# A change to a kernel

A Trainium2 kernel in Tile. Each change is traced through the code before it is run; then its result is given, and at the end why.

## The inputs

From the reference program:

~~~python
D_MODEL = 1024
BATCH = 1
SEQ = 2048
DEPTH = 1
MIX_WIDTH = D_MODEL
CONV_WIDTH = MIX_WIDTH // 2
SGU_WIDTH = MIX_WIDTH - CONV_WIDTH
HEAD_DIM = 64
CONV_HEADS = CONV_WIDTH // HEAD_DIM
SGU_HEADS = SGU_WIDTH // HEAD_DIM
CONV_K = 3
CHUNK = 128
IN_COLS = 3 * CONV_WIDTH + 2 * SGU_WIDTH
D_FF = ((8 * D_MODEL // 3 + 255) // 256) * 256
N_MOD = 6
EPS = 1e-6
kernel_name = "hybrid_shortconv_chunked_sgu_adaln"
_first_inputs = setup_inputs
_narrow_inputs = setup_inputs
_drawn_inputs = setup_inputs
def setup_inputs(seed: int = 0) -> dict:
    key = jax.random.key(seed)
    ks = jax.random.split(key, 20)
    f32 = jnp.float32
    nrm = lambda k, shape, scale: jax.random.normal(k, shape, f32) * scale
    gain = lambda k, shape: 1.0 + 0.02 * jax.random.normal(k, shape, f32)
    return {
        "x": nrm(ks[0], (BATCH, SEQ, D_MODEL), 1.0),
        "c": nrm(ks[1], (BATCH, D_MODEL), 1.0),
        "w_mod": nrm(ks[2], (DEPTH, D_MODEL, N_MOD * D_MODEL), D_MODEL ** -0.5),
        "b_mod": nrm(ks[3], (DEPTH, N_MOD * D_MODEL), 0.01),
        "norm_mix": gain(ks[4], (DEPTH, D_MODEL)),
        "w_in": nrm(ks[5], (DEPTH, D_MODEL, IN_COLS), D_MODEL ** -0.5),
        "conv_w": nrm(ks[6], (DEPTH, CONV_K, CONV_WIDTH), CONV_K ** -0.5),
        "v_norm": gain(ks[7], (DEPTH, SGU_WIDTH)),
        "w_s": nrm(ks[8], (DEPTH, SGU_HEADS, CHUNK, CHUNK), CHUNK ** -0.5),
        "b_s": gain(ks[9], (DEPTH, SGU_HEADS, CHUNK)),
        "out_norm_a": gain(ks[10], (DEPTH, CONV_WIDTH)),
        "out_norm_b": gain(ks[11], (DEPTH, SGU_WIDTH)),
        "w_out": nrm(ks[12], (DEPTH, MIX_WIDTH, D_MODEL), MIX_WIDTH ** -0.5),
        "norm_ffn": gain(ks[13], (DEPTH, D_MODEL)),
        "w_up": nrm(ks[14], (DEPTH, D_MODEL, 2 * D_FF), D_MODEL ** -0.5),
        "w_down": nrm(ks[15], (DEPTH, D_FF, D_MODEL), D_FF ** -0.5),
        "norm_final": gain(ks[16], (D_MODEL,)),
    }
def setup_inputs(seed=0):
    import zlib
    import numpy as np
    out = dict(_first_inputs(seed))
    spreads = {}
    factors = {'b_mod': 3.433,
     'norm_mix': 3.884,
     'v_norm': 8.0,
     'b_s': 8.0,
     'out_norm_a': 7.032,
     'out_norm_b': 7.067,
     'norm_ffn': 4.388,
     'norm_final': 2.906}
    for name, (base, spread) in spreads.items():
        noise = np.random.default_rng([zlib.crc32(name.encode()), seed]).standard_normal(out[name].shape)
        drawn = base * np.exp(spread * noise) if base else spread * noise
        out[name] = __import__('jax').numpy.asarray(drawn.astype(out[name].dtype))
    for name, factor in factors.items():
        out[name] = (out[name] * factor).astype(out[name].dtype)
    return out
def setup_inputs(seed=0):
    out = dict(_narrow_inputs(seed))
    wider = {'v_norm': 6.12, 'b_s': 4.27, 'out_norm_a': 3.33, 'out_norm_b': 3.36, 'norm_final': 3.24}
    for name, times in wider.items():
        mean = out[name].mean()
        out[name] = (mean + times * (out[name] - mean)).astype(out[name].dtype)
    return out
def setup_inputs(seed=0):
    import zlib
    import numpy as np
    out = dict(_drawn_inputs(seed))
    spreads = {}
    factors = {}
    for name, (base, spread) in spreads.items():
        noise = np.random.default_rng([zlib.crc32(name.encode()), seed]).standard_normal(out[name].shape)
        drawn = base * np.exp(spread * noise) if base else spread * noise
        out[name] = __import__('jax').numpy.asarray(drawn.astype(out[name].dtype))
    for name, factor in factors.items():
        out[name] = (out[name] * factor).astype(out[name].dtype)
    return out
~~~

## The kernel

This version passes the check below.

~~~python
from contextlib import ExitStack, nullcontext
import concourse.bass as bass
import concourse.tile as tile
from concourse import mybir
from concourse.masks import make_identity
from concourse._compat import with_exitstack
F32 = mybir.dt.float32
F32R = mybir.dt.float32r
AF = mybir.ActivationFunctionType
ALU = mybir.AluOpType
P = 128
S = 2048
D = 1024
CW = 512
FF = 2816
HD = 64
NH = 8
Q = 512
NQ = S // Q
NB = 2
QB = NQ // NB
KT = D // P
CT = CW // P
NJ = FF // P
NPR = NJ // 2
EPS = 1e-6
HS = 0.375 ** 0.2
V_NMIX, V_NFFN, V_NFIN, V_ONA, V_ONB, V_CW, V_BMOD, V_BS = 0, 8, 16, 24, 28, 32, 44, 92
NVEC = 100
U_CONV, U_V, U_U, U_OUT, U_FF = 0, 12, 16, 20, 28
NU = U_FF + 3 * NJ
LEFT = {"P1": "A11", "P2": "A12", "P3": "S4", "P4": "A22", "P5": "S1", "P6": "S2", "P7": "S3"}
RIGHT = {"P1": "B11", "P2": "B21", "P3": "B22", "P4": "T4", "P5": "T1", "P6": "T2", "P7": "T3"}
RIGHTS = tuple(RIGHT.values())
@with_exitstack
def trunk_kernel(
    ctx: ExitStack,
    tc: tile.TileContext,
    xT: bass.AP,
    crow: bass.AP,
    wpair: bass.AP,
    wmodT: bass.AP,
    vecs: bass.AP,
    vnorm: bass.AP,
    wsT: bass.AP,
    wts: bass.AP,
    outT: bass.AP,
):
    nc = tc.nc
    const = ctx.enter_context(tc.tile_pool(name="const", bufs=1))
    pool = ctx.enter_context(tc.tile_pool(name="pool", bufs=1))
    psum = ctx.enter_context(tc.tile_pool(name="psum", bufs=8, space=bass.MemoryType.PSUM))
    gd = [{n: tc.dram_tile([P, NB, Q], F32, name=f"gd_{p}_{n}") for n in RIGHTS} for p in range(NPR)]
    sd = [tc.dram_tile([P, 4, 512], F32, name=f"sd_{p}") for p in range(NPR)]
    hd = [{n: tc.dram_tile([P, 4, Q], F32, name=f"hd_{b}_{n}") for n in RIGHTS} for b in range(NB)]
    xd = [[tc.dram_tile([P, 4, Q], F32, name=f"xd_{b}_{k}") for k in range(4)] for b in range(NB)]
    rd = [[tc.dram_tile([P, Q], F32, name=f"rd_{b}_{i}") for i in range(QB)] for b in range(NB)]
    def ps_tile(name):
        return psum.tile([P, Q], F32, tag="ps", name=name)
    def panel(name, shape, dt=F32R):
        return pool.tile(shape, dt, tag="panel", name=name, bufs=14)
    def xslot(name, shape, dt=F32):
        return pool.tile(shape, dt, tag="x", name=name, bufs=4)
    def wslot(name):
        return pool.tile([P, 2, 512], F32R, tag="w", name=name, bufs=6)
    def rawslot(name):
        return pool.tile([P, 1024], F32, tag="raw", name=name, bufs=4)
    def tmx(name):
        return pool.tile([P, Q + 2], F32, tag="t", name=name, bufs=17)
    def tmp(name):
        return tmx(name)[:, :Q]
    vec = const.tile([P, NVEC], F32, name="vec")
    ident = const.tile([P, P], F32, name="ident")
    ones_r = {n: const.tile([P, P], F32R, name=f"ones_{n}") for n in (D, CW)}
    for n, ones in ones_r.items():
        nc.vector.memset(ident, 1.0 / n)
        nc.vector.tensor_copy(ones, ident)
    ones_d = ones_r[D].bitcast(F32)
    eps_t = const.tile([P, 1], F32, name="eps_t")
    nc.vector.memset(eps_t, EPS * HS ** -2)
    make_identity(nc, ident)
    mod = const.tile([P, 48], F32, name="mod")
    gain = const.tile([P, 2, KT], F32, name="gain")
    halo = const.tile([P, CT, 2], F32, name="halo")
    nc.vector.memset(halo, 0.0)
    vn_b = const.tile([P, CW], F32, name="vn_b")
    def vcol(i):
        return vec[:, i:i + 1]
    def gcol(dt):
        return mod[:, 40 + dt:41 + dt]
    def rsqrt_into(r, ms, n):
        nc.scalar.activation(r, ms, AF.Abs_reciprocal_sqrt, bias=eps_t, scale=HS ** -2)
        y = tmp("y")[:, :n]
        a = tmp("a")[:, :n]
        nc.vector.tensor_mul(y, r, r)
        nc.vector.scalar_tensor_tensor(out=y, in0=ms, scalar=EPS, in1=y, op0=ALU.add, op1=ALU.mult)
        nc.vector.scalar_tensor_tensor(
            out=a, in0=y, scalar=-10.0 / 3.0 * HS ** 2, in1=y, op0=ALU.add, op1=ALU.mult
        )
        nc.vector.scalar_tensor_tensor(out=r, in0=a, scalar=5.0 * HS ** 4, in1=r, op0=ALU.add, op1=ALU.mult)
    def square_into(acc, src, first, add=None):
        if first:
            square = nc.scalar.activation(acc, src, AF.Square)
        else:
            sq = tmp("sq")[:, :src.shape[-1]]
            square = nc.scalar.activation(sq, src, AF.Square)
            (add or nc.vector).tensor_add(acc, acc, sq)
        return square.ins
    def rms_finish(ms, n, name):
        r = tmp(f"R_{name}")[:, :n]
        rsqrt_into(r, ms, n)
        return r
    def rms_sum(sums, name, add=None):
        total = sums[0]
        for t in sums[1:]:
            (add or nc.gpsimd).tensor_add(total, total, t)
        hi, lo = [pool.tile([P, Q + 2], F32R, tag="t", name=f"{k}_{name}", bufs=17)[:, :Q] for k in ("hi", "lo")]
        nc.scalar.copy(hi, total)
        nc.vector.tensor_sub(lo, total, hi.bitcast(F32))
        return hi, lo
    def rms_rows(halves, n, name):
        ms = ps_tile(f"ms_{name}")
        for k, h in enumerate(halves):
            nc.tensor.matmul(ms, ones_r[n], h, start=k == 0, stop=k == 1)
        return rms_finish(ms, Q, name)
    def split(dst, src, sub=None):
        nc.scalar.copy(dst[:, 0, :], src)
        (sub or nc.vector).tensor_sub(dst[:, 1, :], src, dst[:, 0, :].bitcast(F32))
    last = {}
    def load_raw(u, name):
        raw = rawslot(f"raw_{name}")
        last["load"] = nc.sync.dma_start(raw, wts[u]).ins
        return raw
    def halves(u, name, slot=None):
        raw = load_raw(u, name)
        out = []
        for k in range(2):
            w = (slot or wslot)(f"w_{name}_{k}")
            split(w, raw[:, k * 512:k * 512 + 512])
            out.append(w)
        return out
    def mm3(ps, l_hi, l_lo, r_hi, r_lo, start, stop, onto=False):
        nc.tensor.matmul(ps, l_hi, r_hi, start=start, stop=False, skip_group_check=onto)
        nc.tensor.matmul(ps, l_hi, r_lo, start=False, stop=False, skip_group_check=onto)
        nc.tensor.matmul(ps, l_lo, r_hi, start=False, stop=stop, skip_group_check=onto)
    def project(ps, ws, hq, kts=range(KT)):
        for kt in kts:
            w = ws[kt // 4]
            ksl = slice(kt % 4 * P, kt % 4 * P + P)
            mm3(ps, w[:, 0, ksl], w[:, 1, ksl], hq[kt][:, 0, :], hq[kt][:, 1, :], kt == 0, kt == KT - 1)
    cw = xslot("cw", [P, 2, D])
    cb = cw[:, 0, :]
    def add_bias(t):
        nc.vector.tensor_add(mod[:, t:t + 1], mod[:, t:t + 1], vcol(V_BMOD + t))
    def modulation(t, w):
        nc.vector.scalar_tensor_tensor(
            out=w, in0=w, scalar=1.0, in1=cb, op0=ALU.mult, op1=ALU.mult, accum_out=mod[:, t:t + 1]
        )
        add_bias(t)
    def gains(i, g0, kt):
        nc.vector.scalar_tensor_tensor(
            out=gain[:, i, kt:kt + 1], in0=mod[:, 24 * i + 8 + kt:24 * i + 9 + kt], scalar=1.0,
            in1=vcol(g0 + kt), op0=ALU.add, op1=ALU.mult,
        )
    todo = list(range(16, 48))
    def more_modulation(n):
        for _ in range(min(n, len(todo))):
            t = todo.pop(0)
            raw = rawslot(f"wm_{t}")
            nc.sync.dma_start(raw, wmodT[t - 16])
            modulation(t, raw)
            if 32 <= t < 40:
                gains(1, V_NFFN, t - 32)
    def scaled(dst, src, r, i, kt):
        nc.vector.scalar_tensor_tensor(
            out=dst, in0=src, scalar=gain[:, i, kt:kt + 1], in1=r, op0=ALU.mult, op1=ALU.mult
        )
    def shifted(h, u, i, kt):
        sh = mod[:, 24 * i + kt:24 * i + kt + 1]
        nc.scalar.activation(h[:, 0, :], u, AF.Identity, bias=sh)
        nc.vector.scalar_tensor_tensor(
            out=h[:, 1, :], in0=u, scalar=sh, in1=h[:, 0, :].bitcast(F32), op0=ALU.add, op1=ALU.subtract
        )
    def load_x(q):
        xs = []
        for kt in range(KT):
            xt = tmx(f"xin_{q}_{kt}")[:, :Q]
            nc.sync.dma_start(xt, xT[q, :, kt, :])
            xs.append(xt)
        return xs
    def x_squares(q, xs, add=None):
        acc = tmp(f"acc_sx_{q}")
        for kt in range(KT):
            square_into(acc, xs[kt], kt == 0, add)
        return acc
    def hi_lo_views(name, n):
        out = []
        for k in range(n // 2):
            t = panel(f"{name}_{k}", [P, 2, 2, Q])
            out += [t[:, 0], t[:, 1]]
        return out
    class Inputs:
        def __init__(self, q):
            self.q, self.h, self.t = q, [], None
        def add(self, src, r, kt, busy=False):
            if kt % 2 == 0:
                self.t = panel(f"h_{self.q}_{kt}", [P, 2, 2, Q])
            h = self.t[:, kt % 2]
            if busy:
                nc.gpsimd.tensor_mul(src, src, r)
                nc.scalar.activation(src, src, AF.Identity, bias=mod[:, kt:kt + 1], scale=gain[:, 0, kt:kt + 1])
                split(h, src)
            else:
                u = tmp(f"u_{self.q}_{kt}")
                scaled(u, src, r, 0, kt)
                shifted(h, u, 0, kt)
            self.h.append(h)
            return h
    class Conv:
        def __init__(self, b):
            self.b = b
            self.ya = None
            self.begun = set()
        def gate(self, ct, i, cg, hc, bg):
            b = self.b
            if self.ya is None:
                self.ya = [xslot(f"ya_{b}_{k}", [P, 4, Q]) for k in range(QB)]
                self.acc = [tmp(f"acc_sa_{b}_{k}") for k in range(QB)]
            cgs = tmp(f"cg_{b}_{ct}_{i}")
            nc.scalar.copy(cgs, cg)
            z = tmx(f"z_{b}_{ct}_{i}")
            nc.vector.tensor_copy(z[:, 0:2], halo[:, ct, :])
            nc.vector.tensor_mul(z[:, 2:], hc, cgs)
            nc.vector.tensor_copy(halo[:, ct, :], z[:, Q:Q + 2])
            t = tmp(f"cv_{b}_{ct}_{i}")
            nc.scalar.mul(t, z[:, 0:Q], vcol(V_CW + ct))
            for k in (1, 2):
                nc.vector.scalar_tensor_tensor(
                    out=t, in0=z[:, k:k + Q], scalar=vcol(V_CW + 4 * k + ct), in1=t,
                    op0=ALU.mult, op1=ALU.add,
                )
            y = self.ya[i][:, ct, :]
            nc.vector.tensor_mul(y, bg, t)
            square_into(self.acc[i], y, i not in self.begun)
            self.begun.add(i)
        def total(self):
            self.sums = [rms_sum([acc], f"a{self.b}_{i}") for i, acc in enumerate(self.acc)]
        def normalise(self, i):
            r = rms_rows(self.sums[i], CW, f"a{self.b}_{i}")
            for ct in range(CT):
                nc.vector.tensor_mul(self.ya[i][:, ct, :], self.ya[i][:, ct, :], r)
        def split(self, i):
            views = hi_lo_views(f"ya_{self.b}_{i}", CT)
            for ct in range(CT):
                scaled_split(views[ct], self.ya[i][:, ct, :], vcol(V_ONA + ct))
            return views
    def scaled_split(h, src, col):
        nc.scalar.mul(h[:, 0, :], src, col)
        nc.vector.scalar_tensor_tensor(
            out=h[:, 1, :], in0=src, scalar=col, in1=h[:, 0, :].bitcast(F32), op0=ALU.mult, op1=ALU.subtract
        )
    def token_rms(t, name):
        n = Q // P
        ms = pool.tile([P, n], F32, tag="ms", name=f"ms_{name}", bufs=1)
        for c in range(n):
            sq = tmp(f"sq_{name}")
            nc.scalar.activation(sq, t[:, c, :], AF.Square, accum_out=ms[:, c:c + 1])
        nc.vector.tensor_scalar_mul(ms, ms, 1.0 / CW)
        r = pool.tile([P, n], F32, tag="rt", name=f"rt_{name}", bufs=2)
        rsqrt_into(r, ms, n)
        return r
    def token_major(u0, hqs, outs, name, after=lambda kt: None):
        pss = [[ps_tile(f"{name}_{i}_{c}") for c in range(Q // P)] for i in range(len(hqs))]
        for kt in range(KT):
            if kt % 2 == 0:
                ws = halves(u0 + kt // 2, f"{name}_{kt // 2}")
            w = ws[kt % 2]
            for i, hq in enumerate(hqs):
                for c in range(Q // P):
                    csl = slice(c * P, c * P + P)
                    mm3(pss[i][c], hq[kt][:, 0, csl], hq[kt][:, 1, csl], w[:, 0, :], w[:, 1, :],
                        kt == 0, kt == KT - 1)
            after(kt)
        for i, out in enumerate(outs):
            for c in range(Q // P):
                nc.scalar.activation(out[:, c, :], pss[i][c], AF.Gelu_apprx_tanh)
    def spatial_gate(u, vn, ws_sb, name):
        for hp in range(NH // 2):
            ps = ps_tile(f"mx_{name}_{hp}").rearrange("p (h c d) -> p h c d", h=2, d=HD)
            for k in range(2):
                h = 2 * hp + k
                dsl = slice(h * HD, h * HD + HD)
                nc.tensor.matmul(ps[:, k], ws_sb[:, h * P:h * P + P], vn[:, :, dsl], start=True, stop=True)
            for k in range(2):
                h = 2 * hp + k
                dsl = slice(h * HD, h * HD + HD)
                nc.vector.scalar_tensor_tensor(
                    out=u[:, :, dsl], in0=ps[:, k], scalar=vcol(V_BS + h), in1=u[:, :, dsl],
                    op0=ALU.add, op1=ALU.mult,
                )
        r = token_rms(u, f"y_{name}")
        for c in range(Q // P):
            nc.vector.tensor_scalar_mul(u[:, c, :], u[:, c, :], r[:, c:c + 1])
    def channel_major(y, name):
        out = hi_lo_views(f"yb_{name}", CT)
        for ct in range(CT):
            ps = ps_tile(f"tr_{name}_{ct}")
            for c in range(Q // P):
                csl = slice(c * P, c * P + P)
                nc.tensor.transpose(ps[:, csl], y[:, c, ct * P:ct * P + P], ident)
            scaled_split(out[ct], ps, vcol(V_ONB + ct))
        return out
    def spatial_weights(dst):
        nc.sync.dma_start(dst.rearrange("p (h i) -> p h i", h=NH), wsT)
        nc.gpsimd.affine_select(
            out=dst.rearrange("p (h i) -> p h i", h=NH), in_=dst.rearrange("p (h i) -> p h i", h=NH),
            compare_op=ALU.is_ge, fill=0.0, base=0, pattern=[[0, NH], [1, P]], channel_multiplier=-1,
        )
    def mixer(b, hT, conv, ws_sb, step):
        vn = [panel(f"v_{b}_{i}", [P, 4, Q], F32) for i in range(QB)]
        conv.total()
        token_major(U_V, hT, vn, f"v{b}", lambda kt: (more_modulation(2), step()))
        for i in range(QB):
            conv.normalise(i)
        for i, v in enumerate(vn):
            r = token_rms(v, f"v{b}_{i}")
            for c in range(Q // P):
                nc.vector.scalar_tensor_tensor(
                    out=v[:, c, :], in0=v[:, c, :], scalar=r[:, c:c + 1], in1=vn_b, op0=ALU.mult, op1=ALU.mult
                )
        us = [panel(f"u_{b}_{i}", [P, 4, Q], F32) for i in range(QB)]
        y = []
        token_major(U_U, hT[:1], us[:1], f"u{b}_0", lambda kt: (more_modulation(1), step()))
        spatial_gate(us[0], vn[0], ws_sb, f"{b}_0")
        y.append(conv.split(0))
        def after(kt):
            step()
            if kt == 5:
                y[0] += channel_major(us[0], f"{b}_0")
        token_major(U_U, hT[1:], us[1:], f"u{b}_1", after)
        spatial_gate(us[1], vn[1], ws_sb, f"{b}_1")
        y.append(conv.split(1))
        return y, lambda: channel_major(us[1], f"{b}_1")
    def out_proj(b, y, late, step):
        xt = [xslot(f"x1_{b}_{k}", [P, 2, 2, Q]) for k in range(4)]
        for k in range(4):
            for d in range(2):
                nc.sync.dma_start(xt[k][:, d], xT[QB * b:QB * b + QB, :, 2 * k + d, :].rearrange("q p c -> p q c"))
        x1 = [xt[dt // 2][:, dt % 2] for dt in range(KT)]
        for i in range(QB):
            acc = tmp(f"s1_{b}_{i}")
            for dt in range(KT):
                ws = halves(U_OUT + dt, f"o{b}_{i}_{dt}")
                ps = ps_tile(f"o{b}_{i}_{dt}")
                project(ps, ws, y[i])
                x = x1[dt][:, i]
                nc.vector.scalar_tensor_tensor(
                    out=x, in0=ps, scalar=mod[:, 16 + dt:17 + dt], in1=x, op0=ALU.mult, op1=ALU.add
                )
                nc.sync.dma_start(xd[b][dt // 2][:, 2 * (dt % 2) + i, :], x)
                if dt < KT - 1:
                    square_into(acc, x, dt == 0)
                else:
                    sq = tmp("sq")
                    nc.scalar.activation(sq, x, AF.Square)
                if (i, dt) == (0, 1):
                    y[1] += late()
                step()
            late_rms.append((b, i, rms_sum([acc, sq], f"1{b}_{i}")))
    late_rms = []
    def finish_rms():
        for b, i, sums in late_rms:
            r = rms_rows(sums, D, f"1{b}_{i}")
            nc.sync.dma_start(rd[b][i], r)
        late_rms.clear()
    class Late:
        def __init__(self):
            self.stores = []
        def put(self, dst, t):
            self.stores.append((dst, t))
        def flush(self):
            with tc.issue_after(last["load"]):
                for dst, t in self.stores:
                    nc.sync.dma_start(dst, t)
            self.stores = []
    def ffn_inputs(b):
        late = Late()
        def put(name, kt, t):
            late.put(hd[b][name][:, kt, :], t)
        def get(i, kt):
            t = tmp(f"b_{b}_{i}_{kt}")
            nc.sync.dma_start(t, xd[b][kt // 2][:, 2 * (kt % 2) + i, :])
            return t
        def scale(i, t):
            nc.gpsimd.tensor_mul(t, t, rs[i])
        def shift(kt, t):
            nc.scalar.activation(
                t, t, AF.Identity, bias=mod[:, 24 + kt:25 + kt], scale=gain[:, 1, kt:kt + 1]
            )
        rs = [tmp(f"r_{b}_{i}") for i in range(QB)]
        for i in range(QB):
            nc.sync.dma_start(rs[i], rd[b][i])
        yield
        for kt in range(4):
            late.flush()
            b11, t1 = get(0, kt), get(1, kt)
            yield
            scale(0, b11)
            scale(1, t1)
            yield
            shift(kt, b11)
            shift(kt, t1)
            put("B11", kt, b11)
            t2 = get(1, kt + 4)
            yield
            late.flush()
            nc.gpsimd.tensor_sub(t1, t1, b11)
            put("T1", kt, t1)
            scale(1, t2)
            yield
            late.flush()
            shift(kt + 4, t2)
            put("B22", kt, t2)
            b21 = get(0, kt + 4)
            yield
            late.flush()
            scale(0, b21)
            yield
            shift(kt + 4, b21)
            put("B21", kt, b21)
            nc.gpsimd.tensor_sub(t2, t2, t1)
            put("T2", kt, t2)
            yield
            late.flush()
            nc.gpsimd.tensor_sub(b11, t2, b11)
            put("T3", kt, b11)
            yield
            late.flush()
            nc.gpsimd.tensor_sub(b21, b21, t2)
            put("T4", kt, b21)
            yield
        late.flush()
    def down_sums():
        late = Late()
        def get(p, name):
            t = tmp(f"{name}_d{p}")
            u = U_FF + 3 * (2 * p + int(name[2]) - 1) + 2
            nc.sync.dma_start(t, wts[u][:, 512 * (int(name[1]) - 1):][:, :512])
            return t
        def put(p, name, t):
            late.put(sd[p][:, ("S2", "S1", "S4", "S3").index(name), :], t)
        for p in range(NPR):
            a21, a22, a11 = [get(p, n) for n in ("A21", "A22", "A11")]
            nc.gpsimd.tensor_add(a21, a21, a22)
            put(p, "S1", a21)
            nc.gpsimd.tensor_sub(a11, a21, a11)
            put(p, "S2", a11)
            yield
            late.flush()
            nc.gpsimd.tensor_sub(a22, a22, a11)
            put(p, "S3", a22)
            a12 = get(p, "A12")
            nc.gpsimd.tensor_sub(a12, a12, a11)
            put(p, "S4", a12)
            yield
            late.flush()
    ORDER_UP = ("P1", "P5", "P6", "P2", "P7", "P3", "P4")
    BACKGROUND_0, BACKGROUND_1 = (1, 2, 4, 5), (2, 5)
    ORDER_DOWN = ("P1", "P6", "P7", "P4", "P5", "P3", "P2")
    class Panel:
        def __init__(self, b):
            self.b, self.t = b, {}
        def load(self, name):
            self.raw = []
            for kt in range(4):
                raw = tmp(f"raw_{name}_{self.b}_{kt}")
                nc.sync.dma_start(raw, hd[self.b][name][:, kt, :])
                self.raw.append(raw)
        def split(self, name):
            self.t[name] = hi_lo_views(f"{name}_{self.b}", 4)
            for kt in range(4):
                split(self.t[name][kt], self.raw[kt])
        def steps(self):
            for p in ORDER_UP:
                self.load(RIGHT[p])
                yield
                self.split(RIGHT[p])
                yield
    class Up:
        def __init__(self, b, j, t):
            self.b, self.j, self.t = b, j, t
            self.w, self.ps = {}, {}
            self.rg, self.ru = [load_raw(U_FF + 3 * j + k, f"gu{b}_{j}_{k}") for k in range(2)]
            self.sx = {}
        def put(self, name, src):
            if name[0] == "A":
                self.w[name] = wslot(f"{name}_{self.b}_{self.j}")
            else:
                k = "S1S2S3S4".index(name) // 4
                if k not in self.sx:
                    self.sx[k] = xslot(f"ws_{self.b}_{self.j}_{k}", [P, 2, 2, 512], F32R)
                self.w[name] = self.sx[k][:, int(name[1]) % 2]
            split(self.w[name], src)
        def weights(self, p):
            a11, a12, a21, a22 = self.rg[:, :512], self.rg[:, 512:], self.ru[:, :512], self.ru[:, 512:]
            if p == "P1":
                self.put("A11", a11)
                nc.gpsimd.tensor_add(a21, a21, a22)
                nc.gpsimd.tensor_sub(a11, a21, a11)
            elif p == "P5":
                self.put("S1", a21)
                nc.gpsimd.tensor_sub(a21, a22, a11)
            elif p == "P6":
                self.put("S2", a11)
            elif p == "P2":
                self.put("A12", a12)
                nc.gpsimd.tensor_sub(a12, a12, a11)
            elif p == "P7":
                self.put("S3", a21)
            elif p == "P3":
                self.put("S4", a12)
            else:
                self.put("A22", a22)
        def product(self, p):
            n = f"{self.b}_{self.j}"
            bank = {"P5": "d", "P3": "d", "P2": "e"}.get(p, "a")
            first = p in ("P1", "P5", "P2")
            if first:
                self.ps[bank] = ps_tile(f"gu{n}_{bank}")
            ps = self.ps[bank]
            w, t = self.w[LEFT[p]], self.t[RIGHT[p]]
            for kt in range(4):
                ksl = slice(kt * P, kt * P + P)
                mm3(ps, w[:, 0, ksl], w[:, 1, ksl], t[kt][:, 0, :], t[kt][:, 1, :],
                    first and kt == 0, kt == 3, not first)
            return getattr(self, "after_" + p)()
        def copy(self, name, bank):
            t = tmp(f"{name}_{self.b}_{self.j}")
            return t, nc.scalar.copy(t, self.ps[bank]).ins
        def after_P1(self):
            self.s, ins = self.copy("s", "a")
            return ins
        def after_P5(self):
            self.c22, ins = self.copy("c22", "d")
            return ins
        def after_P6(self):
            self.u, ins = self.copy("u", "a")
            return ins
        def after_P2(self):
            nc.vector.tensor_add(self.s, self.ps["e"], self.s)
            return nc.scalar.activation(self.s, self.s, AF.Silu).ins
        def after_P7(self):
            return nc.vector.tensor_add(self.c22, self.ps["a"], self.c22).ins
        def after_P3(self):
            nc.vector.tensor_add(self.u, self.ps["d"], self.u)
            nc.scalar.activation(self.u, self.u, AF.Silu)
            return nc.vector.tensor_mul(self.c22, self.c22, self.u).ins
        def after_P4(self):
            return nc.vector.tensor_mul(self.s, self.ps["a"], self.s).ins
    class Pair:
        def __init__(self, b, p, t):
            self.b, self.p = b, p
            self.us = [Up(b, 2 * p + k, t) for k in range(2)]
        def weights(self, prod):
            for u in self.us:
                u.weights(prod)
        def product(self, prod):
            for u in self.us:
                ins = u.product(prod)
            return ins
        def put(self, name, g):
            nc.sync.dma_start(gd[self.p][name][:, self.b, :], g)
        def sums(self):
            (b11, t1), (b21, b22) = [(u.s, u.c22) for u in self.us]
            nc.gpsimd.tensor_sub(t1, t1, b11)
            self.t2 = tmp(f"t2_{self.b}_{self.p}")
            nc.gpsimd.tensor_sub(self.t2, b22, t1)
        def stores(self):
            (b11, t1), (b21, b22) = [(u.s, u.c22) for u in self.us]
            for name, g in (("B11", b11), ("B21", b21), ("B22", b22), ("T1", t1), ("T2", self.t2)):
                self.put(name, g)
            nc.gpsimd.tensor_sub(b11, self.t2, b11)
            nc.gpsimd.tensor_sub(b21, b21, self.t2)
        def last_stores(self):
            self.put("T3", self.us[0].s)
            self.put("T4", self.us[1].s)
    def ups(panels, begin, backgrounds):
        todo = [(b, p) for b in range(NB) for p in range(NPR)]
        pair, before = begin, None
        for n, (b, p) in enumerate(todo):
            after = Pair(*todo[n + 1], panels[todo[n + 1][0]].t) if n + 1 < len(todo) else None
            bg = backgrounds[b]
            due = pair.due
            for k, prod in enumerate(ORDER_UP):
                ins = pair.product(prod)
                with tc.issue_after(ins):
                    if k == 0 and due:
                        pair.weights(due)
                    if k and after:
                        after.weights(ORDER_UP[k - 1])
                if p == NPR - 1 and b + 1 < NB:
                    if k:
                        panels[b + 1].split(RIGHT[ORDER_UP[k - 1]])
                    panels[b + 1].load(RIGHT[prod])
                elif p == 0 and b and k == 0:
                    panels[b].split(RIGHT[ORDER_UP[-1]])
                if before:
                    if k == 0:
                        before.sums()
                    if k == 3:
                        with tc.issue_after(last["load"]):
                            before.stores()
                    if k == 5:
                        with tc.issue_after(last["load"]):
                            before.last_stores()
                if k in (BACKGROUND_0, BACKGROUND_1)[b]:
                    next(bg, None)
            if after:
                after.due = ORDER_UP[-1]
            if p == NPR - 1:
                for _ in bg:
                    pass
            before, pair = pair, after
        return before
    def down(last_pair):
        x, ps = [[] for _ in range(NB)], {}
        fs = [Finish(b, x[b]) for b in range(NB)]
        def left(prod, p):
            w = wslot(f"{LEFT[prod]}_d{p}")
            name = LEFT[prod]
            if name[0] == "A":
                src = wts[U_FF + 3 * (2 * p + int(name[2]) - 1) + 2][:, 512 * (int(name[1]) - 1):][:, :512]
            else:
                src = sd[p][:, ("S2", "S1", "S4", "S3").index(name), :]
            raw = tmp(f"raw_{name}_d{p}")
            last["load"] = nc.sync.dma_start(raw, src).ins
            split(w, raw)
            return w
        def right(prod, p):
            t = panel(f"{RIGHT[prod]}_d{p}", [P, 2, NB * Q])
            raw = rawslot(f"raw_{RIGHT[prod]}_d{p}")
            nc.sync.dma_start(raw, gd[p][RIGHT[prod]].rearrange("p b q -> p (b q)"))
            split(t, raw)
            return [t[:, :, b * Q:b * Q + Q] for b in range(NB)]
        def products(prod, p, b, w, t, first, ss=range(4)):
            for s in ss:
                ssl = slice(s * P, s * P + P)
                mm3(ps[b, s], w[:, 0, ssl], w[:, 1, ssl], t[:, 0, :], t[:, 1, :],
                    first and p == 0, p == NPR - 1, not first)
        def update(b, s, hi, i):
            dt = s + 4 * hi
            nc.vector.scalar_tensor_tensor(
                out=x[b][dt][:, i], in0=ps[b, s], scalar=gcol(dt), in1=x[b][dt][:, i], op0=ALU.mult, op1=ALU.add
            )
        lands = {"P1": (0, 0), "P6": (0, 1), "P7": (1, 1), "P4": (1, 0), "P5": (1, 1), "P3": (0, 1)}
        early = {("P1", p): (left("P1", p), right("P1", p)) for p in range(3)}
        last_pair.sums()
        last_pair.stores()
        last_pair.last_stores()
        for prod in ORDER_DOWN[:-1]:
            first = prod in ("P1", "P5")
            if first:
                for b in range(NB):
                    for s in range(4):
                        ps[b, s] = ps_tile(f"d_{prod}_{b}_{s}")
            for p in range(NPR):
                w, t = early.pop((prod, p), None) or (left(prod, p), right(prod, p))
                for b in range(NB):
                    products(prod, p, b, w, t[b], first)
                if prod == "P1" and 2 <= p < 10:
                    b, k = (p - 2) % 2, (p - 2) // 2
                    xt = (panel if b else xslot)(f"x2_{b}_{k}", [P, 2, 2, Q], F32)
                    with tc.issue_after(last["load"]):
                        nc.sync.dma_start(xt.rearrange("p a q c -> p (a q) c"), xd[b][k])
                    x[b] += [xt[:, 0], xt[:, 1]]
                if p in (3, 7) and prod in ("P5", "P3"):
                    fs[p // 4].squares(int(prod == "P3"), range(4, KT))
            for b in range(NB):
                for s in range(4):
                    update(b, s, *lands[prod])
        lag = 6
        rights, lefts = {}, {}
        for n in range(NPR + lag):
            while len(rights) < min(n + 3, NPR):
                rights[len(rights)] = right("P2", len(rights))
            for b in range(NB):
                p = n - b * lag
                for k in range(5 if n == NPR + 1 else 3):
                    if 0 <= p + k < NPR and (b, p + k) not in lefts:
                        lefts[b, p + k] = left("P2", p + k)
                if p == 0:
                    for s in range(4):
                        ps[b, s] = ps_tile(f"d_P2_{b}_{s}")
                if 0 <= p < NPR - 3 * b:
                    products("P2", p, b, lefts[b, p], rights[p][b], True)
            if n == 0:
                for f in fs:
                    f.squares(1, range(4))
                    f.add_up(1)
            if n in (2, 4):
                fs[n // 2 - 1].normalise(1)
            if n == NPR - 1:
                for s in range(4):
                    update(0, s, 0, 0)
                    fs[0].square(0, s)
                fs[0].add_up(0, nc.vector)
            if n == NPR + 1:
                fs[0].normalise(0, spare=True)
        for s in range(4):
            for p in range(NPR - 3, NPR):
                products("P2", p, 1, lefts[1, p], rights[p][1], True, [s])
            update(1, s, 0, 0)
            fs[1].square(0, s)
            if s < 3:
                nc.vector.tensor_add(fs[1].sums[0][0], fs[1].sums[0][0], fs[1].sums[0][s + 1])
        ms = ps_tile("ms_last")
        nc.tensor.matmul(ms, ones_d, fs[1].sums[0][0], start=True, stop=False)
        nc.tensor.matmul(ms, ones_d, fs[1].sums[0][4], start=False, stop=True)
        fs[1].normalise(0, rms_finish(ms, Q, "last"))
    class Finish:
        def __init__(self, b, x):
            self.b, self.x, self.sums, self.total = b, x, {}, {}
        def add_up(self, i, add=None):
            self.total[i] = rms_sum(self.sums[i], f"f{self.b}_{i}", add)
        def square(self, i, dt):
            sq = tmp("sq")
            nc.scalar.activation(sq, self.x[dt][:, i], AF.Square)
            self.sums.setdefault(i, []).append(sq)
        def squares(self, i, dts=range(KT)):
            acc = tmp(f"sf_{self.b}_{i}")
            for dt in dts:
                square_into(acc, self.x[dt][:, i], dt == dts[0], nc.gpsimd)
            self.sums.setdefault(i, []).append(acc)
        def normalise(self, i, r=None, spare=False):
            if r is None:
                r = rms_rows(self.total[i], D, f"f{self.b}_{i}")
            for dt in range(KT):
                xi = self.x[dt][:, i]
                if spare:
                    nc.scalar.mul(xi, xi, vcol(V_NFIN + dt))
                    nc.gpsimd.tensor_mul(xi, xi, r)
                else:
                    nc.vector.scalar_tensor_tensor(
                        out=xi, in0=xi, scalar=vcol(V_NFIN + dt), in1=r, op0=ALU.mult, op1=ALU.mult
                    )
                nc.sync.dma_start(outT[QB * self.b + i, :, dt, :], xi)
    def start():
        n = 8
        nc.scalar.activation(mod[:, 0:1], eps_t, AF.Silu)
        c_sb = rawslot("c_sb")[:1, :]
        nc.sync.dma_start(c_sb, crow)
        xs = load_x(0)
        nc.sync.dma_start(vec, vecs)
        cps = [ps_tile(f"c_{k}") for k in range(2)]
        for k in range(2):
            nc.tensor.matmul(cps[k], ones_d[:1, :], c_sb[:, k * Q:k * Q + Q], start=True, stop=True)
        ms = ps_tile("ms_x0")
        conv = Conv(0)
        pss = [ps_tile(f"c0_{u}_0") for u in range(n)]
        acc = tmp("sx_0")
        for kt in range(KT):
            square = square_into(acc, xs[kt], kt == 0)
            if kt in (3, 5):
                k = (kt - 3) // 2
                with tc.issue_after(square):
                    nc.scalar.activation(cb[:, k * Q:k * Q + Q], cps[k], AF.Silu, scale=float(D))
        nc.tensor.matmul(ms, ones_d, acc, start=True, stop=True)
        h0 = Inputs(0)
        for kt in range(KT):
            pair = xslot(f"wp_{kt}", [P, 2, D])
            nc.sync.dma_start(pair, wpair[kt])
            raw = rawslot(f"raw_c0_k{kt}")
            nc.sync.dma_start(
                raw.rearrange("p (u c) -> p u c", u=n),
                wts[U_CONV:U_CONV + n, :, kt * P:kt * P + P].rearrange("u p c -> p u c"),
            )
            if kt == 0:
                nc.gpsimd.tensor_mul(pair[:, 0, :], pair[:, 0, :], cb)
                nc.scalar.activation(pair[:, 0, :], pair[:, 0, :], AF.Copy, accum_out=mod[:, 0:1])
            else:
                with tc.issue_after(head) if kt == 1 else nullcontext():
                    modulation(kt, pair[:, 0, :])
            with tc.issue_after(head) if kt == 1 else nullcontext():
                modulation(8 + kt, pair[:, 1, :])
            gains(0, V_NMIX, kt)
            w = panel(f"c0_k{kt}", [P, 2, 1024])
            split(w, raw, nc.gpsimd)
            if kt == 0:
                r = rms_finish(ms, Q, "x0")
                with tc.issue_after(nc.cur_bb.bb.instructions[-1]):
                    add_bias(0)
            h = h0.add(xs[kt], r, kt)
            head = nc.cur_bb.bb.instructions[-1]
            for u in range(n):
                sl = slice(u * P, u * P + P)
                mm3(pss[u], w[:, 0, sl], w[:, 1, sl], h[:, 0, :], h[:, 1, :], kt == 0, kt == KT - 1)
        xs = []
        for k in range(2):
            half = panel(f"x_1_{k}", [P, 4, Q], F32)
            nc.sync.dma_start(half, xT[1, :, 4 * k:4 * k + 4, :])
            xs += [half[:, t, :] for t in range(4)]
        total = rms_sum([x_squares(1, xs)], "x1")
        row = {(u, 0): ps for u, ps in enumerate(pss)}
        def unit(u, i, h, ws=None):
            ws = ws or halves(U_CONV + u, f"c0_{u}_{i}")
            row[u, i] = ps_tile(f"c0_{u}_{i}")
            project(row[u, i], ws, h)
        def gate(ct, i):
            conv.gate(ct, i, *[row[3 * ct + k, i] for k in range(3)])
        gate(0, 0)
        gate(1, 0)
        unit(8, 0, h0.h)
        r = rms_rows(total, D, "x1")
        h1 = Inputs(1)
        for kt in range(KT):
            h1.add(xs[kt], r, kt)
        gate(2, 0)
        spatial_weights(cw[:, 1, :])
        nc.sync.dma_start(vn_b, vnorm.partition_broadcast(P))
        for u in (9, 10, 11):
            unit(u, 0, h0.h)
        gate(3, 0)
        for u in (9, 10, 11, 8, 6, 7, 0, 1, 2, 3, 4, 5):
            unit(u, 1, h1.h)
            more_modulation(1)
            if u in (11, 7, 2, 5):
                gate(u // 3, 1)
        return [h0.h, h1.h], conv, cw[:, 1, :]
    def prepare(b, hT):
        for i in range(QB):
            q = QB * b + i
            with tc.issue_after(last["load"]):
                xs = load_x(q)
            yield
            h = Inputs(q)
            hT.append(h.h)
            acc = tmp(f"sx_{q}")
            for kt in range(KT):
                square_into(acc, xs[kt], kt == 0, nc.gpsimd)
                yield
            total = rms_sum([acc], f"x{q}")
            for _ in range(4):
                yield
            r = rms_rows(total, D, f"x{q}")
            for kt in range(KT):
                h.add(xs[kt], r, kt, True)
                yield
    def restart(b, hT, step):
        conv = Conv(b)
        ws_sb = xslot(f"ws_{b}", [P, D])
        spatial_weights(ws_sb)
        for ct in range(CT):
            ws = [halves(U_CONV + 3 * ct + k, f"c{b}_{ct}_{k}") for k in range(3)]
            for i in range(QB):
                row = []
                for k in range(3):
                    ps = ps_tile(f"c{b}_{3 * ct + k}_{i}")
                    project(ps, ws[k], hT[i])
                    row.append(ps)
                conv.gate(ct, i, *row)
                step()
            if ct == 0:
                finish_rms()
        return hT, conv, ws_sb
    def stepper(g, n=1):
        return lambda: [next(g, None) for _ in range(n)]
    hT, conv, ws_sb = start()
    h0, hT = hT, []
    def later():
        for _ in range(14):
            yield
        yield from prepare(1, hT)
    g = later()
    y, late = mixer(0, h0, conv, ws_sb, stepper(g))
    out_proj(0, y, late, stepper(g, 2))
    for _ in g:
        pass
    g = ffn_inputs(0)
    step = stepper(g)
    restart_step = lambda: None if late_rms else step()
    hT, conv, ws_sb = restart(1, hT, restart_step)
    y, late = mixer(1, hT, conv, ws_sb, stepper(g, 2))
    for _ in g:
        pass
    panels = [Panel(b) for b in range(NB)]
    def begin():
        yield from panels[0].steps()
    g = begin()
    out_proj(1, y, late, stepper(g))
    for _ in g:
        pass
    first = Pair(0, 0, panels[0].t)
    for prod in ORDER_UP:
        first.weights(prod)
    first.due = None
    def inputs():
        finish_rms()
        yield from ffn_inputs(1)
    down(ups(panels, first, [inputs(), down_sums()]))
def _columns(a):
    return a.reshape(-1, P).T
def _k_tiles(w):
    return w.reshape(-1, P, w.shape[1]).transpose(1, 0, 2)
def _layouts(x, c, w_mod, b_mod, norm_mix, w_in, conv_w, v_norm, w_s, b_s,
             out_norm_a, out_norm_b, w_out, norm_ffn, w_up, w_down, norm_final):
    import numpy as np
    units = []
    for ct in range(CT):
        for k in (1, 2, 0):
            o = k * CW + ct * P
            units.append(_k_tiles(w_in[0][:, o:o + P]))
    for o in (2048, 1536):
        for k in range(4):
            units.append(_k_tiles(w_in[0][2 * k * P:(2 * k + 2) * P, o:o + CW]))
    for dt in range(KT):
        units.append(_k_tiles(w_out[0][:, dt * P:dt * P + P]))
    for j in range(NJ):
        units.append(_k_tiles(w_up[0][:, j * P:j * P + P]))
        units.append(_k_tiles(w_up[0][:, FF + j * P:FF + j * P + P]))
        units.append(w_down[0][j * P:j * P + P])
    pairs = w_mod[0].T.reshape(6, KT, P, D)[:2].transpose(1, 2, 0, 3)
    vecs = np.concatenate(
        [_columns(norm_mix[0]), _columns(norm_ffn[0]), _columns(norm_final), _columns(out_norm_a[0]),
         _columns(out_norm_b[0]), _columns(conv_w[0].reshape(-1)), _columns(b_mod[0]), b_s[0].T], axis=1)
    return {
        "xT": x[0].T.reshape(KT, P, NQ, Q).transpose(2, 1, 0, 3),
        "crow": c[0],
        "wpair": pairs,
        "wmodT": w_mod[0].T.reshape(48, P, D)[16:],
        "vecs": vecs,
        "vnorm": v_norm[0],
        "wsT": w_s[0].transpose(2, 0, 1),
        "wts": np.stack([u.reshape(P, 1024) for u in units]),
    }
def kernel(**inputs):
    import numpy as np
    import concourse.bacc as bacc
    from concourse.bass_utils import run_bass_kernel_spmd
    nc = bacc.Bacc("TRN2", target_bir_lowering=False, num_devices=1, dynamic_dma_scratch_size=1024)
    arrays, args = {}, []
    for name, a in _layouts(**{k: np.asarray(v) for k, v in inputs.items()}).items():
        a = np.ascontiguousarray(a)
        arrays[f"in_{name}"] = a
        args.append(nc.dram_tensor(f"in_{name}", a.shape, mybir.dt.from_np(a.dtype), kind="ExternalInput").ap())
    out = nc.dram_tensor("outT", (NQ, P, KT, Q), F32, kind="ExternalOutput").ap()
    with tile.TileContext(nc) as tc:
        trunk_kernel(tc, *args, out)
    r = run_bass_kernel_spmd(nc, [arrays], core_ids=[0])
    got = r.results[0]["outT"]
    return np.ascontiguousarray(got.transpose(0, 3, 2, 1)).reshape(1, S, D)
~~~

## The check

Each version is built for the chip and then run in the instruction-level simulator with its race detector on. The run must end, and the outputs must be finite and agree with the reference within bounds. A version can fail by a data race, a semaphore race, a deadlock, NaN or inf, wrong values, a read of memory that it has not written, or a refusal by the build. The simulator fills memory that was never written with NaN and refuses most reads of bytes that still belong to an earlier tile. Tile gives a tile its slot at its first write; tiles of one tag take their slots in the order in which the code first writes them, while other ready work may be reordered; a deadlock over slots is found when the kernel is built.

## Change 1, to the kernel above

~~~diff
--- before.py
+++ after.py
@@ -681,11 +681,11 @@
         lag = 6
         rights, lefts = {}, {}
         for n in range(NPR + lag):
-            while len(rights) < min(n + 3, NPR):
+            while len(rights) < min(n + (4 if n < 4 else 3), NPR):
                 rights[len(rights)] = right("P2", len(rights))
             for b in range(NB):
                 p = n - b * lag
-                for k in range(5 if n == NPR + 1 else 3):
+                for k in range(5 if n == NPR + 1 or n < 4 else 3):
                     if 0 <= p + k < NPR and (b, p + k) not in lefts:
                         lefts[b, p + k] = left("P2", p + k)
                 if p == 0:
@@ -693,12 +693,12 @@
                         ps[b, s] = ps_tile(f"d_P2_{b}_{s}")
                 if 0 <= p < NPR - 3 * b:
                     products("P2", p, b, lefts[b, p], rights[p][b], True)
-            if n == 0:
-                for f in fs:
-                    f.squares(1, range(4))
-                    f.add_up(1)
             if n in (2, 4):
-                fs[n // 2 - 1].normalise(1)
+                fs[n // 2 - 1].squares(1, range(4))
+            if n in (3, 5):
+                fs[n // 2 - 1].add_up(1)
+            if n in (6, 8):
+                fs[n // 2 - 3].normalise(1)
             if n == NPR - 1:
                 for s in range(4):
                     update(0, s, 0, 0)
@@ -894,6 +894,8 @@
         first.weights(prod)
     first.due = None
     def inputs():
+        for _ in range(2):
+            yield
         finish_rms()
         yield from ffn_inputs(1)
     down(ups(panels, first, [inputs(), down_sums()]))
~~~

### Trace

1. The diff, hunk by hunk.
 - `rights` prefetch: for n < 4 the target is n+4 instead of n+3. This touches tag "panel" (14 slots), tag "raw" (4) and DRAM tiles `gd`.
 - `lefts` prefetch: five ahead instead of three for n < 4. This touches tag "w" (6 slots) and tag "t" (17).
 - The Finish work for i=1 moves. Squares go from n=0 to n=2 and 4, `add_up(1)` goes to n=3 and 5, and `normalise(1)` goes from n=2 and 4 to n=6 and 8. This touches tags "t" and "ps" (8 slots, one bank each), `x[b]` and `outT`.
 - `inputs()`: two empty yields come before `finish_rms()`. This touches late sums in "t", one "ps" tile per row and DRAM `rd`.

2. Rights. NPR = 22 // 2 = 11. At n=0, 1, 2, 3 the target is 4, 5, 6, 7, and n=4 asks for 7 again, so nothing is loaded there. n=5 loads the eighth. Each panel p lives until `products` for b=1 at n=p+6. The four `x2_1_k` tiles also sit in "panel". At n=3 the total is 7+4 = 11. At n=8 all 11 rights are loaded and p=0, 1 are done, giving 9+4 = 13 of 14. There is room, and the peak is unchanged.

3. Lefts, run by hand in code order, with (b,p) as names.
 - n=0: (0,0) to (0,4) are loaded, 5 slots.
 - n=1: (0,5), with 1 to 5 live, 5 slots. For b=1, p=-5 and p+4=-1, so nothing is loaded.
 - n=2: (0,6), with 2 to 6 live. After product (0,2), b=1 has p=-4, and k=4 gives (1,0). Live: 3, 4, 5, 6 and (1,0), 5 slots.
 - n=3: (0,7) makes 3 to 7 plus (1,0), 6 slots. After product (0,3), (1,1) again makes 6.
 - n=4 and n=5 load nothing new.
 - n=6: (0,8) gives 6, 7, 8, (1,0), (1,1), 5 slots. Then (1,2) gives 5 after product (0,6).
 - n=7: (0,9) gives 7, 8, 9, (1,1), (1,2). n=8: (0,10) is loaded.
 - n=12: five for b=1, as in the printed constant.
 Six is reached but never exceeded. The "w" tag closes.

4. Sums under the later squares. Does anything alter `x` at i=1, dt 0–3 between n=0 and n=4? The remaining `update` calls in the P2 phase are `update(0, s, 0, 0)` and `update(1, s, 0, 0)`, both i=0. `lands["P3"]` = (0, 1) finished i=1 before the phase. `sums[1]` already holds the accumulator for dt 4–7 from the P3 loop, the squares append the second at n=2 and 4, and `add_up(1)` reads both at n=3 and 5. The indices are f0: n=2, 3, 6 (6//2-3 = 0) and f1: n=4, 5, 8 (8//2-3 = 1). Every name is filled before it is read, and the arithmetic is unchanged.

5. Delayed `finish_rms`. Block 0's background advances at k in (1, 2, 4, 5). The first two calls hit the empty yields, so `finish_rms` runs at k=4 of the first pair. At that point each of two `Up` objects holds banks "a" and "d", and "e" was released by `after_P2` at k=3. That is 4 banks plus one `ms`, which fits 8. In "t" there are four hi/lo tiles, six of s, c22, u, and r, y, a, about 13 of 17. `ffn_inputs` has 1 + 4·9 = 37 yields. With two more that is 39, against 44 calls in block 0, and the tail loop drains the rest. `rd` is written before `rs` is loaded, in the same generator. Closed.

6. PSUM in the P2 phase. `ps_tile` gives `psum.tile([P, Q], F32, tag="ps")` with bufs=8, and 512 fp32 fill one 2 KiB bank. The Trainium skill's PSUM page gives 8 such banks per partition, so there is no ninth.
 - n=0: `ps[0, s]` takes four. They are accumulated through p=10 at n=10 and read only by `update(0, s, 0, 0)` under `if n == NPR - 1`, n=10.
 - n=6: for b=1, p = 6 - 6 = 0, so `ps[b, s] = ps_tile(f"d_P2_{b}_{s}")` takes four more and products (1,0) write them. They live until the final s loop. Eight of eight are held.
 - After that b loop, in the same trip n=6, `fs[0].normalise(1)` calls `rms_rows`, which does `ms = ps_tile(...)` and two matmuls into it.
 In the old position (n=2, 4) only `ps[0, *]` was open, so `ms` was a fifth bank. Now it asks for a ninth.

7. Could `ms` simply wait until n=10 releases the banks? It gets a slot only after products (0,7) to (0,10) and an `update(0, ...)`. Those products sit later in the code but do not read `ms`, so other ready work might overtake it. What they need has to be checked.
 - By the end of n=6, lefts (0,7) and (0,8) exist. (0,9) is requested at n=7 and (0,10) at n=8.
 - `left` does `raw = tmp(...)`, a tile of tag "t", filled by DMA before `split`.
 - `normalise(1)` at n=6 goes through `rms_finish`, `r = tmp(f"R_{name}")`, whose first write is `nc.scalar.activation(r, ms, AF.Abs_reciprocal_sqrt, ...)`, then `y` and `a`. These are tag "t" as well and are written in code before the raw tiles of (0,9) and (0,10).

8. Following the cycle. Tiles of one tag are first written in code order. The raw tile of (0,9) therefore comes after `R_f0_1`. `R_f0_1` reads `ms`. `ms` needs a bank of `d_P2_0_*`. That bank is freed by `update(0, s, 0, 0)`, which reads the sum after product (0,10). Product (0,10) needs left (0,10), whose raw tile is behind `R_f0_1`. The chain returns to its start. Prefetching five lefts does not break it, because at n=4, 5 and 6 the range is 3 and stops at (0,8).

9. Could a bank free earlier? `ps[1, s]` could only stay unallocated if its first write came after `ms`, but products (1,0) precede `normalise` in the code and share tag "ps". They take their four banks first, since the P3 banks were all released by the `update` calls before P2. No schedule leaves a bank. The second call at n=8 has the same defect.

10. The later normalise calls do not: n=12 follows the release at n=10, and `ms_last` comes after block 0's banks are free.

11. Ranking. The prefetches, the sums and the delayed background are sound. The `ms` tile at n=6 finds all eight banks held, and its wait is circular through the order of tag "t". This is certain on every schedule and precedes any value being computed, so the build should report a slot deadlock.

Verdict before the run: it deadlocks (chance of passing: 4 in 100).

### Result

The version deadlocked.

~~~text
DeadlockException: Deadlock detected!
Tile ms_f0_1_14377 (needed by I-14378, InstMatmult from kernel.py::124) is waiting for a slot of tag 'ps' of pool 'psum' (bufs=8); all of that tag's slots are held by d_P2_0_0_14181, d_P2_0_1_14182, d_P2_0_2_14183, d_P2_0_3_14184, d_P2_1_0_14361, d_P2_1_1_14362, d_P2_1_2_14363, d_P2_1_3_14364.
If the tiles on a line above must be live at the same time, raise bufs= for their tag or give some of them another tag.
  line 948, in kernel: with tile.TileContext(nc) as tc:
~~~

## Trying a fix

Steps 6 to 9 found it: `ms_f0_1`, waiting in tag 'ps', is the ninth bank at n=6, and its eight holders are `d_P2_0_0` to `d_P2_1_3`. A repair must issue both block means before trip 6 opens block 1's banks; n=5 is the last such trip.

~~~diff
--- before.py
+++ after.py
@@ -698,6 +698,6 @@
             if n in (3, 5):
                 fs[n // 2 - 1].add_up(1)
-            if n in (6, 8):
-                fs[n // 2 - 3].normalise(1)
+            if n in (4, 5):
+                fs[n - 4].normalise(1)
             if n == NPR - 1:
                 for s in range(4):
~~~

At n=4 and 5 only four `d_P2_0_*` banks are open, so each mean takes a free bank, ahead of `d_P2_1_*` in code order. `add_up(1)` precedes both calls, at n=3 and at n=5 itself. The remaining risk is hidden elsewhere: tag "w" reaches six of six at n=3, and block 0's background ends exactly on its fortieth call, just before the last pair loads `hd[1]`. Both counts close, so a pass is likely. Chance of passing: 88 in 100.

The patched version passed the check.

The pass confirms that both `ms` tiles get a bank at n=4 and n=5; the patched version was not run on a chip. The patch cures the fault and gives up only the later placement at n=6 and 8. "must issue both block means before trip 6" is too strong: after `update(0, s, 0, 0)` at n=10, four banks are free again, and the wait of a second call at n=8 does not close through tag `t` (see the hindsight). The prefetch and background hunks passed together here, so this run proves none of them alone.

## Why change 1 failed

A tile waiting for a slot gets one only if a holder can be released without anything that must follow the waiter. The check gives the order rule: tiles of one tag are first written in code order. Here the return runs from tag `ps` through tag `t`. Before the change, n=2 and 4 kept both normalise calls ahead of the b=1 sums. The patch restores that protection.

On a chip. The build stops while the instructions are being ordered, so no program exists and nothing reaches a chip.

The trace in hindsight. Steps 6 to 8 decided it, and the result bears out the held banks; the return through tag `t` is read from the code. The last sentence of step 9, "The second call at n=8 has the same defect", is false. That call also asks for a ninth bank, but left (0,10) and the last right are requested at n=8 ahead of it in code. Products (0,9) and (0,10) and `update(0, s, 0, 0)` therefore need no tile that is first written after `R_f1_1`, so block 0's banks can be released while `ms_f1_1` waits. This is read from the code; no version with only that call late was run.

Step 5 sets 39 yields against 44 calls and a tail loop that drains the rest. The reads that matter are those of `panels[b + 1].load` in the last pair: 40 calls (ten pairs of four) precede the first of them, and 44 precede the load of `T4`, the last. With 39 yields the fortieth call ends the generator, final flush included, so the tail loop finds nothing left.

The counts for `panel` (peak 13 of 14) and `w` (six of six) recount correctly. Step 2's rule that each panel p lives until n=p+6 is false for p=8 to 10, because `if 0 <= p < NPR - 3 * b` leaves their b=1 products to the final s loop; the peak is not changed by this. The build stopped the failing version before it ran; the patched version ran with the other hunks in place and passed.

To carry over. When a step that needs a PSUM tile moves to another loop trip, count the accumulators open at that trip, including those opened earlier in the same trip. If they hold every slot, follow whether releasing one needs anything that must wait for the moved step, such as a tile whose first write comes after that of a tile of the same tag that the moved step writes.
